# A change to a kernel

A Trainium2 kernel in raw Bass for eight cores. Each change is traced through the code before it is run; then its result is given, and at the end why.

## The inputs

From the reference program:

~~~python
D_MODEL = 1024
BATCH = 2
SEQ = 8192
DEPTH = 1
CHUNK = 64
N_LEFT_CHUNKS = 8
BAND = (N_LEFT_CHUNKS + 1) * CHUNK
MIX_WIDTH = D_MODEL
CONV_WIDTH = MIX_WIDTH // 2
ATTN_WIDTH = MIX_WIDTH - CONV_WIDTH
HEAD_DIM = 64
N_HEADS = ATTN_WIDTH // HEAD_DIM
CONV_KERNEL = 31
MAX_REL = 128
D_FF = 2816
FFN_CONV_KERNEL = 3
IN_COLS = 2 * CONV_WIDTH + 3 * ATTN_WIDTH
EPS = 1e-6
NEG_INF = -1e30
kernel_name = "chunk_causal_conformer_hybrid_block"
def setup_inputs(seed: int = 0) -> dict:
    key = jax.random.key(seed)
    ks = jax.random.split(key, 20)
    L = DEPTH
    nrm = jax.random.normal
    f32 = jnp.float32
    return {
        "x": nrm(ks[0], (BATCH, SEQ, D_MODEL), f32),
        "norm_mix_pre": 1.0 + 0.05 * nrm(ks[1], (L, D_MODEL), f32),
        "w_in": nrm(ks[2], (L, D_MODEL, IN_COLS), f32) * D_MODEL ** -0.5,
        "conv_dw_w": nrm(ks[3], (L, CONV_KERNEL, CONV_WIDTH), f32) * CONV_KERNEL ** -0.5,
        "conv_dw_b": 0.01 * nrm(ks[4], (L, CONV_WIDTH), f32),
        "conv_ln_g": 1.0 + 0.05 * nrm(ks[5], (L, CONV_WIDTH), f32),
        "conv_ln_b": 0.01 * nrm(ks[6], (L, CONV_WIDTH), f32),
        "rel_bias": 0.5 * nrm(ks[7], (L, N_HEADS, 2 * MAX_REL + 1), f32),
        "w_out": nrm(ks[8], (L, MIX_WIDTH, D_MODEL), f32) * MIX_WIDTH ** -0.5,
        "norm_mix_post": 1.0 + 0.05 * nrm(ks[9], (L, D_MODEL), f32),
        "norm_ffn_pre": 1.0 + 0.05 * nrm(ks[10], (L, D_MODEL), f32),
        "w_up": nrm(ks[11], (L, D_MODEL, 2 * D_FF), f32) * D_MODEL ** -0.5,
        "ffn_dw_w": nrm(ks[12], (L, FFN_CONV_KERNEL, 2 * D_FF), f32) * FFN_CONV_KERNEL ** -0.5,
        "ffn_dw_b": 0.01 * nrm(ks[13], (L, 2 * D_FF), f32),
        "w_down": nrm(ks[14], (L, D_FF, D_MODEL), f32) * D_FF ** -0.5,
        "norm_ffn_post": 1.0 + 0.05 * nrm(ks[15], (L, D_MODEL), f32),
    }
~~~

## The kernel

This version passes the check below. Parts that the changes do not touch are left out, as marked.

~~~python
import itertools
import numpy as np
from contextlib import ExitStack
import concourse.bass as bass
import concourse.mybir as mybir
from concourse.bass_utils import run_bass_kernel_spmd
F32 = mybir.dt.float32
BF16 = mybir.dt.bfloat16
AF = mybir.ActivationFunctionType
ALU = mybir.AluOpType
D = 1024
NT = 21
NQ = 17
OWN = 2048
DFF = 2816
EPS = 1e-6
NB = 53200
NH = 260
NO = 257
QL = 32
class Waiter:
    def __init__(self, eng):
        self.eng = eng
        self.passed = {}
    def wait_ge(self, sem, n):
        if n > 0 and self.passed.get(sem.name, 0) < n:
            self.eng.wait_ge(sem, n)
            self.passed[sem.name] = n
# ... lines 29 to 42 left out
STEPS = [(g, hp, pk) for g in range(2, 6) for hp in range(4) for pk in range(5)]
NS = len(STEPS)
NP = NS // 2
PACKS = [[(0, 0, 1), (5, 1, 3)], [(1, 0, 2), (6, 2, 2)], [(2, 0, 3), (7, 3, 1)], [(3, 0, 4)], [(4, 0, 4)]]
NEAR = [(slice(0, 3), 0, 3), (slice(1, 4), 0, 3), (slice(2, 4), 0, 2), (slice(0, 4, 3), 2, 2), (slice(0, 2), 1, 2)]
class Copy:
    def __init__(self, bank, eng, job):
        self.bank, self.eng, self.job, self.n = bank, eng, job, None
VALUES = ((0, 1), (2, 3), (4,), (5, 6, 7), (8, 9))
DVE_JOBS = (18, 20, 23, 25, 28, 30)
CENTERED = {0: [0], 1: [1], 4: [2], 6: [3], 9: [4], 11: [5], 14: [6], 16: [7]}
SCALED = {2: [0, 1], 7: [2, 3], 12: [4, 5], 17: [6, 7]}
TANH = {18: 0, 20: 1, 21: 2, 23: 3, 25: 4, 26: 5, 28: 6, 30: 7}
FIRST_OUT = {35: 0, 36: 1, 37: 2, 38: 3}
SWISH = {19: 0, 21: 1, 22: 2, 24: 3, 26: 4, 27: 5, 29: 6, 31: 7}
Z_STORE = {2: 0, 7: 1, 12: 2, 17: 3}
Z_LOAD = {4: 0, 9: 1, 14: 2, 19: 3}
# ... lines 60 to 73 left out
ORDER = list(range(5, 17)) + [4] + list(range(17, 21)) + [0, 1, 2, 3]
GROUP0 = {0: 0, 1: 4, 2: 5, 3: 9, 4: 13, 5: 17}
def plan_glu():
    out = []
    def block(g, c, h, inside=(), behind=()):
        out.extend([("gate", (g, c, h)), ("sig", (g, c, h))])
        out.extend(inside)
        out.extend([("val", (g, c, h)), ("mul", (g, c, h))])
        out.extend(behind)
    T, Q, U, C, W = [lambda i, k=k: (k, i) for k in ("tile", "square", "norm", "cast", "wqkv")]
# ... lines 84 to 113 left out
GLU = plan_glu()
BLOCK = {}
MIX = {}
# ... lines 117 to 121 left out
N_BLOCK, N_MIX = len(BLOCK), len(MIX)
def tokens(g, h):
    if g == 1:
        return 96, 32
    return (0, 512) if h is None else (256 * h, 256)
E_AT = {3: 0, 5: 1, 7: 2, 11: 3, 13: 4, 15: 5, 17: 6, 19: 7}
HALO_SCORE = {19: 0, 21: 1, 23: 2, 25: 3}
HALO_AV = {21: 0, 23: 1, 25: 2, 27: 3}
SEQ = [(H, j, iv) for H in range(2) for j in range(22) for iv in range(2)]
NRING, PF = 8, 6
def build_program():
    nc = bass.Bass("TRN2", target_bir_lowering=False)
    dr = lambda name, shape, dt=F32, kind="ExternalInput": nc.dram_tensor(name, shape, dt, kind=kind).ap()
# ... lines 135 to 151 left out
    h1s = nc.dram_tensor("h1s", [OWN, D], F32).ap()
    scr1 = nc.dram_tensor("scr1", [4, 128, 8, NH], BF16).ap()
    scr2 = nc.dram_tensor("scr2", [4, 8, 128, NO], F32).ap()
    with ExitStack() as es:
        big = es.enter_context(nc.sbuf_tensor("big", [128, NB], F32))
        PS = es.enter_context(nc.psum_tensor("ps", [128, 8, 512], F32))
        sem = lambda name: es.enter_context(nc.semaphore(name))
        sems = lambda name, n: [sem("%s%d" % (name, i)) for i in range(n)]
        def view(off, shape, dt):
            n = int(np.prod(shape))
            nb = n * (4 if dt == F32 else 2)
            assert off % 4 == 0 and nb % 4 == 0 and off + nb <= NB * 4, (off, nb)
            ap = big[:, off // 4:(off + nb) // 4]
            if dt != F32:
                ap = ap.bitcast(dt)
            if len(shape) == 2:
                ap = ap.rearrange("p (a b) -> p a b", a=shape[0])
            elif len(shape) == 3:
                ap = ap.rearrange("p (a b c) -> p a b c", a=shape[0], b=shape[1])
            return ap
        ident_f = view(0, [128], F32)
        ident_b = view(512, [128], BF16)
        smat = view(768, [128], BF16)
        gbA = view(1024, [1024], F32)
        gbB = view(5120, [1024], F32)
        cvt = view(9216, [40], F32)
        fdw = view(9600, [44, 4], F32)
        flag = view(10304, [1], F32)
        nh1 = view(10308, [1], F32)
        rden = view(10312, [8], F32)
        stat = view(10344, [448], F32)
        cols = [0]
        def newstats(n):
            i = cols[0]
            cols[0] += n
            assert cols[0] <= 448
            return [stat[:, i + k:i + k + 1] for k in range(n)]
        warm = newstats(1)[0]
        half_ln = stat[:, cols[0]:cols[0] + 8]
        cols[0] += 8
        cfar = stat[:, cols[0]:cols[0] + 8]
        cols[0] += 8
        nfar = stat[:, cols[0]:cols[0] + 8]
        cols[0] += 8
        ss1, ms1, rs1 = newstats(NT), newstats(NT), newstats(NT)
        ss2, ms2, rs2 = newstats(NQ), newstats(NQ), newstats(NQ)
        ss3, ms3, rs3 = newstats(NQ), newstats(NQ), newstats(NQ)
        ss4, ms4, rs4 = newstats(17), newstats(17), newstats(16)
        E = view(12288, [8, 4, 128], BF16)
        kT = view(28672, [4, 13 * 128], BF16)
        V1 = view(41984, [13, 8, 65], BF16)
        qT = [view(55552 + i * 4096, [4, 512], BF16) for i in range(2)]
        qh = view(63744, [4, 32], BF16)
        pT_ring = [view(o, [2, 512], BF16) for o in (64000, 66048, 68096, 200832, 203648)]
        attn_tok = view(70144, [4, 512], BF16)
        T = [view(64000 + i * 5120, [20, 16, 8], BF16) for i in range(4)]
        hin = view(84480, [4, 8, NH], BF16)
        conv_outT = view(74240, [4, OWN], BF16)
        attn_outT = view(90752, [4, OWN], BF16)
        attn_h = view(107136, [4, 32], BF16)
        conv_h = view(12264, [4, 2], BF16)
        hglu = view(108160, [4, 8, NH], BF16)
        cf = [view(108160 + i * 8320, [8, NO], F32) for i in range(4)]
        zst = [view(108160 + i * 8320, [8 * NO], F32) for i in range(4)]
        mean, var = [view(142080 + i * 1152, [NO], F32) for i in range(2)]
        cb_ring = [view(144384 + i * 1152, [2, NO], BF16) for i in range(3)]
        csq_ring = [view(147840 + i * 1152, [2, NO], BF16) for i in range(3)]
        tanh_b = [view(o, [4, NO], F32) for o in (146304, 142080)]
        near = [view(101120, [5, 256], F32), view(60032, [3, 256], F32)]
        uT = {2: view(124800, [8, 512], BF16), 1: view(132992, [8, 128], BF16), 0: view(135040, [8, 512], BF16)}
        for i in range(3):
            uT[3 + i] = view(176256 + i * 8192, [8, 512], BF16)
# ... lines 224 to 234 left out
        ones = view(60032, [128], F32)[0:1, :]
        g_row = gbB[0:1, :]
        wst = [view(o, [1024], F32) for o in (84480, 88576, 92672, 96768, 100864, 80384, 143232, 147328)]
        W_out = view(176256, [8, 1024], BF16)
# ... lines 239 to 243 left out
        W_down = view(45184, [22, 1024], BF16)
        act_T = view(90240, [22, 1024], BF16)
# ... lines 246 to 251 left out
        junkF = view(168064, [1024], BF16)
# ... lines 253 to 258 left out
        psb = lambda b: PS[:, b, :]
# ... lines 260 to 262 left out
        def tile_dst(i):
            w = ORDER[i]
            g = group_of(w)
            j = w - GROUP0[g]
            return uT[g][:, :, j * 128:(j + 1) * 128]
        d_g0, d_id, d_const, d_taps, d_gain2, d_gain3 = sem("d_g0"), sem("d_id"), sem("d_const"), sem("d_taps"), sem("d_gain2"), sem("d_gain3")
        d_x, d_wg, d_wqkv = sems("d_x", 8), sems("d_wg", 8), sem("d_wqkv")
# ... lines 270 to 276 left out
        conv_mm, sums_mm, sc_mm, av_mm, job_mm = sem("conv_mm"), sem("sums_mm"), sem("sc_mm"), sem("av_mm"), sem("job_mm")
        wo_first, wo_mm, tr2, up_mm, dn_mm = sem("wo_first"), sem("wo_mm"), sem("tr2"), sem("up_mm"), sem("dn_mm")
        warmed, sq1, cp1, sig, cpa, expE = sem("warmed"), sem("sq1"), sem("cp1"), sem("sig"), sem("cpa"), sem("expE")
        hexp, csq, lnst, pexp, tanh_s = sem("hexp"), sem("csq"), sem("lnst"), sem("pexp"), sem("tanh_s")
        sq2, sq3, cp2, xs_cp, ta_s, gelu_s, sq4 = sem("sq2"), sem("sq3"), sem("cp2"), sem("xs_cp"), sem("ta_s"), sem("gelu_s"), sem("sq4")
        ones_set, gain_cp, idb, u1, wg_cast, glu = sem("ones_set"), sem("gain_cp"), sem("idb"), sem("u1"), sem("wg_cast"), sem("glu")
        cpd, T_set, far_neg, E_mask, hmul, hrec, hnorm, hcopy = sem("cpd"), sem("T_set"), sem("far_neg"), sem("E_mask"), sem("hmul"), sem("hrec"), sem("hnorm"), sem("hcopy")
        cadd, cbf, var_s, centered, scaled, reord = sem("cadd"), sem("cbf"), sem("var_s"), sem("centered"), sem("scaled"), sem("reord")
        pmul, orec, onorm = sem("pmul"), sem("orec"), sem("onorm")
        gmul2, h1_s, u2_s, tap1, tap0, ffmul, omul, oadd = sem("gmul2"), sem("h1_s"), sem("u2_s"), sem("tap1"), sem("tap0"), sem("ffmul"), sem("omul"), sem("oadd")
        nh1_set, mean1, rstd1, vones, vflag, halved, affine = sem("nh1_set"), sem("mean1"), sem("rstd1"), sem("vones"), sem("vflag"), sem("halved"), sem("affine")
        mean2, rstd2, mean3, rstd3, mean4, rstd4, edge_s = sem("mean2"), sem("rstd2"), sem("mean3"), sem("rstd3"), sem("mean4"), sem("rstd4"), sem("edge_s")
        seq_b, count, flip = plan_projections()
        copies_b = dict(count)
        jobs = plan_attention(count)
        in_kv = {}
        for c in jobs.values():
            in_kv[c.job] = c
        of_copy = {"act": cpa, "dve": cpd}
        job_i = {}
        for g in (3, 4, 5):
            for j in range(4):
                job_i[(g, "v", j)] = len(job_i) + 1
            for c in range(4):
                job_i[(g, "k", c)] = len(job_i) + 1
                job_i[(g, "q", c)] = len(job_i) + 1
        pair = lambda i: 2 * ((i + 1) % 3)
        rows = lambda i: 128 if i else 2
        PU = [PS[:, 3 * i:3 * i + 3, :] for i in range(2)]
        PU2 = [PS[:, 2 * i:2 * i + 2, :] for i in range(3)]
        PD = PS[:, 6:8, :]
        down_bank = lambda tile: 6 if tile % 2 == 0 else 2
        h1w_count = lambda i: 16 * (i // 4 + (1 if i % 4 else 0))
        fill_cols = lambda H: (3, 0, 342) if H == 0 else (2, 2, 512)
        tail_at = {2 * k: NQ + k for k in range(7)}
        multiplied = lambda i: (wo_first, 1) if i == 1 else (wo_mm, max(i, 1))
        def copy_parts(job):
            g, kind, j = job
            if kind == "v":
                return V1[:, slot_of(GROUP0[g] + j), :, 0:64], lambda b: psb(b).rearrange("p (h d) -> p h d", h=8)
            if kind == "k":
                s = slot_of(GROUP0[g]) * 128
                n = 128 if g == 1 else 512
                return kT[:, j, s:s + n], lambda b: psb(b)[:, :n]
            if g == 1:
                return qh[:, j, :], lambda b: psb(b)[:, :QL]
            return qT[g % 2][:, j, :], lambda b: psb(b)[:, :]
        block_bank = {}
        job_bank, halo_bank, hav_bank = {}, {}, {}
        turn = itertools.cycle(range(6))
        for block in BLOCK:
            block_bank[block] = next(turn)
        for n in range(1, len(seq_b) + 1):
            job_bank[n] = next(turn)
            if n in HALO_SCORE:
                halo_bank[HALO_SCORE[n]] = [next(turn), next(turn)]
            if n in HALO_AV:
                hav_bank[HALO_AV[n]] = next(turn)
        HALO_OUT_BANK = next(turn)
        def b_copy(n, x):
            g, kind, j, _ = seq_b[n - 1]
            if (g, kind) == (0, "k"):
                return (kT[:, j, 0:384], psb(job_bank[n])[:, 128:512]) if x else (kT[:, j, 12 * 128:13 * 128], psb(job_bank[n])[:, 0:128])
            dst, src = copy_parts((g, kind, j))
            return dst, src(job_bank[n])
        def pe_program():
            pe, at = nc.tensor, Waiter(nc.tensor)
            free = {}
            ring = [0]
            def take_bank():
                b = ring[0] % 6
                ring[0] += 1
                if b in free:
                    at.wait_ge(*free[b])
                return b
            def tile_transposes(i):
                ub, pt = ubr[i % 4], psb16(6 + i % 2)
                at.wait_ge(u1, i + 1)
                at.wait_ge(idb, 1)
                at.wait_ge(cp1, i - 1)
                for k in range(8):
                    ins = pe.transpose(out=pt[:, k * 128:(k + 1) * 128], in_=ub[:, k * 128:(k + 1) * 128], identity=ident_b)
                ins.then_inc(tr1, 1)
# ... lines 360 to 431 left out
            def channel_sums(u):
                at.wait_ge(cp1, NT)
                at.wait_ge(cbf, u + 1)
                at.wait_ge(csq, 2 * u + 2)
                for j in range(2):
                    blk = 2 * u + j
                    for bank, src in ((6, cb_ring[u % 3]), (7, csq_ring[u % 3])):
                        ins = pe.matmul(psb(bank)[:, :NO], lhsT=smat, rhs=src[:, j, :], start=(blk == 0), stop=(blk == 31))
                ins.then_inc(sums_mm, 1)
# ... lines 441 to 460 left out
            def take_gen(c):
                if c.bank in held:
                    at.wait_ge(of_copy[held[c.bank].eng], held[c.bank].n)
                else:
                    at.wait_ge(csq, 32)
                held[c.bank] = c
            def job_block(c):
                g, kind, j = c.job
                take_gen(c)
                for k in range(8):
                    if kind == "v":
                        lhs, rhs = uT[g][:, k, j * 128:(j + 1) * 128], W_qkv[:, k, 1024:1536]
                    else:
                        col = j * 128 + (512 if kind == "k" else 0)
                        lhs, rhs = W_qkv[:, k, col:col + 128], uT[g][:, k, 0:512]
                    ins = pe.matmul(psb(c.bank), lhsT=lhs, rhs=rhs, start=(k == 0), stop=(k == 7))
                ins.then_inc(job_mm, 1)
            def kv_ready(g, kind, j):
                if g == 2:
                    at.wait_ge(*made[(g, kind, j)])
                else:
                    c = in_kv[(g, kind, j)]
                    at.wait_ge(of_copy[c.eng], c.n)
# ... lines 484 to 565 left out
            def ffn_transposes(i):
                m = rows(i)
                ub, pt = ub4[i % 3][0:m, :], psb16(6 + i % 2)
                if i < 2:
                    at.wait_ge(onorm, 16)
                at.wait_ge(u2_s, i + 1)
                at.wait_ge(cp2, i - 1)
                for k in range(8):
                    ins = pe.transpose(out=pt[:, k * 128:k * 128 + m], in_=ub[:, k * 128:(k + 1) * 128], identity=ident_b[0:m, 0:m])
                ins.then_inc(tr2, 1)
            for t in range(NQ):
# ... lines 577 to 580 left out
            def up_block(si):
                H, j, iv = SEQ[si]
                nv, m0, mw = fill_cols(H)
                wr = wring[si % NRING]
                at.wait_ge(d_wup[si % NRING], 16 * (si // NRING + 1))
                at.wait_ge(cp2, 9 if H == 0 else 17)
                if H == 0:
                    pu = PU[si % 2]
                    at.wait_ge(ta_s, si - 1)
                else:
                    pu = PU2[(0, 2, 1)[(si - 44) % 3]]
                    at.wait_ge(ta_s, si - 2)
                    if si == 46:
                        at.wait_ge(omul, 8)
                for k, v in [(k, v) for v in range(nv) for k in range(8)] if si < 2 else [(k, v) for k in range(8) for v in range(nv)]:
                    if si < 2 and k == 0:
                        at.wait_ge(gmul2, (15, 15, 16, 16, 17, 17)[3 * si + v])
                    c0 = 1024 * H + m0 + mw * v
                    ins = pe.matmul(pu[:, v, 0:mw], lhsT=wr[:, k, :], rhs=u2T[:, k, c0:c0 + mw], start=(k == 0), stop=(k == 7))
                ins.then_inc(up_mm, 1)
            def down_tile(tile):
                i, b = tile % 8, down_bank(tile)
                if i == 0:
                    at.wait_ge(d_wdown, 16 * 22)
                if tile == 0:
                    at.wait_ge(cp2, NQ)
                at.wait_ge(omul, tile - 1)
                for half, f in [(half, f) for f in range(22) for half in range(2)] if i == 0 else [(half, f) for half in range(2) for f in range(22)]:
                    if i == 0 and half == 0 and f >= 17:
                        at.wait_ge(ffmul, 22 * (tile // 8) + f + 1)
                    elif i == 0 and half == 0 and f == 0:
                        at.wait_ge(ffmul, 22 * (tile // 8) + 17)
                    ins = pe.matmul(psb(b + half), lhsT=act_T[:, f, i * 128:(i + 1) * 128], rhs=W_down[:, f, half * 512:(half + 1) * 512],
                                    start=(f == 0), stop=(f == 21))
                    if f == 21:
                        ins.then_inc(dn_mm, 1)
            for H in range(2):
                for si in range(44 * H, 44 * H + 44):
                    up_block(si)
                    if si in tail_at and tail_at[si] - 6 < NQ:
                        ffn_transposes(tail_at[si] - 6)
                for tile in range(8 * H, 8 * H + 8):
                    down_tile(tile)
        def act_program():
            act, at = nc.scalar, Waiter(nc.scalar)
            def square1(i):
                at.wait_ge(d_x[i % 8], 16 * (i // 8 + 1))
                at.wait_ge(sq1, i)
                act.activation(out=junk1, in_=xring[i % 8], func=AF.Square, accum_out=ss1[i]).then_inc(sq1, 1)
            def tile_copy(i):
                at.wait_ge(tr1, i + 1)
                act.copy(out=tile_dst(i), in_=psb16(6 + i % 2).rearrange("p (k t) -> p k t", k=8)).then_inc(cp1, 1)
            def sigmoid(what):
                g, c, h = what
                N, n = tokens(g, h)[1], MIX[what]
                at.wait_ge(glu_mm, BLOCK["gate", what])
                at.wait_ge(glu, n - 2)
                act.activation(out=sigr[n % 2][:, :N], in_=psb(block_bank["gate", what])[:, :N], func=AF.Sigmoid).then_inc(sig, 1)
            act.dma_start(out=g_row, in_=gvec_d[0:1, :]).then_inc(d_g0, 16)
            act.dma_start(out=ident_f, in_=ident_d).then_inc(d_id, 16)
            at.wait_ge(nh1_set, 1)
            act.activation(out=warm, in_=nh1, func=AF.Square).then_inc(warmed, 1)
            for kind, what in GLU:
                if kind == "square":
# ... lines 645 to 686 left out
            at.wait_ge(sums_mm, 16)
            act.mul(out=mean, in_=psb(6)[:, :NO], mul=1.0 / 512).then_inc(lnst, 1)
            def copy_out(c):
                dst, src = copy_parts(c.job)
                at.wait_ge(job_mm, job_i[c.job])
                g, kind, _ = c.job
                at.wait_ge(av_mm if kind == "v" else sc_mm, 20 * (g - 3))
                act.copy(out=dst, in_=src(c.bank)).then_inc(cpa, 1)
            def exp_step(s):
                at.wait_ge(sc_mm, s + 1)
                at.wait_ge(av_mm, s - 4)
                act.activation(out=pT_ring[s % 5], in_=PS[:, 2 * (s % 2):2 * (s % 2) + 2, :], func=AF.Exp, scale=0.125).then_inc(pexp, 1)
            def tanh_half(i):
                cc, q = divmod(i, 2)
                at.wait_ge(affine, cc + 1)
                at.wait_ge(scaled, 8)
                at.wait_ge(reord, (0, 0, 1, 3, 4, 6, 7, 9)[i])
                act.activation(out=tanh_b[q], in_=zst[cc].rearrange("p (r n) -> p r n", r=8)[:, 4 * q:4 * q + 4, :], func=AF.Tanh).then_inc(tanh_s, 1)
            for P in range(-1, NP):
                for s in (2 * P + 2, 2 * P + 3):
                    if s < NS:
                        exp_step(s)
                if P == -1:
                    at.wait_ge(var_s, 3)
                    act.activation(out=var, in_=var, func=AF.Ln).then_inc(lnst, 1)
                    at.wait_ge(lnst, 2)
                    act.activation(out=var, in_=var, func=AF.Exp, scale=-0.5).then_inc(lnst, 1)
                if P in jobs and jobs[P].eng == "act":
                    copy_out(jobs[P])
                if P in TANH:
                    tanh_half(TANH[P])
                if P == 30:
                    at.wait_ge(u1, NT)
                    act.dma_start(out=gbA, in_=gvec_d[2:3, :].partition_broadcast(128)).then_inc(d_gain2, 16)
                    act.dma_start(out=gbB, in_=gvec_d[1:2, :].partition_broadcast(128)).then_inc(d_gain2, 16)
            def ffn_copy(i):
                at.wait_ge(tr2, i + 1)
                ptv = psb16(6 + i % 2).rearrange("p (k t) -> p k t", k=8)
                if i >= 1:
                    act.copy(out=u2T[:, :, 2 + 128 * (i - 1):2 + 128 * i], in_=ptv).then_inc(cp2, 1)
                else:
                    act.activation(out=u2T[:, :, 0:2], in_=ptv[:, :, 0:2], func=AF.Identity, scale=flag).then_inc(cp2, 1)
            def square2(i):
                m = rows(i)
                at.wait_ge(*multiplied(i))
                at.wait_ge(sq3, i - 2)
                at.wait_ge(sq2, i)
                act.activation(out=two(junk4[0:m, :]), in_=PS[0:m, pair(i):pair(i) + 2, :], func=AF.Square, accum_out=ss2[i][0:m, :]).then_inc(sq2, 1)
            def square3(i):
                m = rows(i)
                at.wait_ge(h1_s, i + 1)
                at.wait_ge(sq2, min(i + 3, NQ))
                at.wait_ge(sq3, i)
                act.activation(out=junk4[0:m, :], in_=h1r4[i % 4][0:m, :], func=AF.Square, accum_out=ss3[i][0:m, :]).then_inc(sq3, 1)
            def out_step(t):
                if 0 <= t - 7 < NQ:
                    ffn_copy(t - 7)
                if 0 <= t - 1 < NQ - 1:
                    square2(t - 1)
                if 0 <= t - 3 < NQ:
                    square3(t - 3)
# ... lines 748 to 750 left out
            def gelu(si):
                H, j, iv = SEQ[si]
                at.wait_ge(tap0, si + 1)
                if si == 0:
                    at.wait_ge(wo_mm, NQ - 1)
                if si == 16:
                    at.wait_ge(tr2, NQ)
                    at.wait_ge(h1_s, NQ)
                    at.wait_ge(sq3, NQ)
                act.activation(out=act_T[:, j, :], in_=tA[si % 3][:, 2:1026], func=AF.Gelu_apprx_tanh).then_inc(gelu_s, 1)
            def square4(tile):
                at.wait_ge(dn_mm, 2 * tile + 2)
                at.wait_ge(sq4, tile)
                if tile == 0:
                    at.wait_ge(d_h1w[1], h1w_count(13))
                    at.wait_ge(u2_s, NQ)
                act.activation(out=junkF, in_=PS[:, down_bank(tile):down_bank(tile) + 2, :].rearrange("p a b -> p (a b)"), func=AF.Square, accum_out=ss4[tile]).then_inc(sq4, 1)
            for si, (H, j, iv) in enumerate(SEQ):
                if si == 10:
                    at.wait_ge(gmul2, NQ)
                    act.dma_start(out=gbB, in_=gvec_d[3:4, :].partition_broadcast(128)).then_inc(d_gain3, 16)
                if si == 0:
                    square2(NQ - 1)
                nv, m0, mw = fill_cols(H)
                pu = (PU[si % 2] if H == 0 else PU2[(0, 2, 1)[(si - 44) % 3]])[:, :, 0:mw]
                cbk = (22 + j) if iv else j
                ta, xs = tA[si % 3], xsb[si % 2]
                at.wait_ge(up_mm, si + 1)
                at.wait_ge(tap0, si - 1)
                at.wait_ge(edge_s, si - 1)
                act.copy(out=xs[:, m0:1026].rearrange("p (v m) -> p v m", v=nv), in_=pu).then_inc(xs_cp, 1)
                if si >= 3:
                    if SEQ[si - 3][2]:
                        at.wait_ge(ffmul, (si - 3) // 2 + 1)
                    else:
                        at.wait_ge(gelu_s, (si - 3) // 2 + 1)
                act.activation(out=ta[:, m0:1026].rearrange("p (v m) -> p v m", v=nv), in_=pu, func=AF.Identity, scale=fdw[:, cbk, 2:3],
                               bias=fdw[:, cbk, 3:4]).then_inc(ta_s, 1)
                if si in tail_at:
                    out_step(tail_at[si])
                if iv:
                    gelu(si - 1)
                if si % 44 == 43:
                    for tile in range(8 * H, 8 * H + 8):
                        if tile < 15:
                            square4(tile)
            for h in range(2):
                at.wait_ge(dn_mm, 31 + h)
                at.wait_ge(sq4, 15)
                act.activation(out=junkF[:, h * 512:(h + 1) * 512], in_=psb(down_bank(15) + h), func=AF.Square, accum_out=ss4[15 + h]).then_inc(sq4, 1)
            at.wait_ge(oadd, 17)
            act.dma_start(out=out_d[15 * 128:16 * 128, 512:1024], in_=ot[1][:, 512:1024]).then_inc(d_outl[1], 16)
        def dve_program():
            dve, at = nc.vector, Waiter(nc.vector)
            def normalise1(i):
                at.wait_ge(rstd1, i + 1)
                at.wait_ge(gain_cp, 1)
                at.wait_ge(tr1, i - 3)
                dve.scalar_tensor_tensor(out=ubr[i % 4], in0=xring[i % 8], scalar=rs1[i], in1=gbA, op0=ALU.mult, op1=ALU.mult).then_inc(u1, 1)
            def glu_mul(what):
                g, c, h = what
                (lo, N), n = tokens(g, h), MIX[what]
                n0 = 0 if g == 1 else 4 + 64 * (g - 2) + lo // 8
                at.wait_ge(sig, n)
                at.wait_ge(glu_mm, BLOCK["val", what])
                dve.tensor_tensor(out=hglu[:, c, :, n0:n0 + N // 8], in0=psb(block_bank["val", what])[:, :N].rearrange("p (n s) -> p s n", s=8),
                                  in1=sigr[n % 2][:, :N].rearrange("p (n s) -> p s n", s=8), op=ALU.mult).then_inc(glu, 1)
            dve.memset(ones, 1.0).then_inc(ones_set, 1)
            at.wait_ge(gain_mm, 1)
            dve.tensor_copy(out=two(gbA), in_=PS[:, 4:6, :]).then_inc(gain_cp, 1)
            at.wait_ge(d_id, 16)
            dve.tensor_copy(out=ident_b, in_=ident_f).then_inc(idb, 1)
            for kind, what in GLU:
                if kind == "norm":
# ... lines 825 to 830 left out
            def build_T(k):
                if k < 4:
                    at.wait_ge(d_taps, 48)
                    at.wait_ge(wg_cast, 8)
                else:
                    at.wait_ge(conv_mm, 2 * (k - 4) + 2)
                dve.tensor_tensor(out=T[k % 4], in0=wsh[:, k * 20:(k + 1) * 20, :].unsqueeze(2).to_broadcast([128, 20, 16, 8]),
                                  in1=mexp.unsqueeze(1).to_broadcast([128, 20, 16, 8]), op=ALU.mult).then_inc(T_set, 1)
            at.wait_ge(u1, NT)
            at.wait_ge(glu, N_MIX)
            for n, (g, kind, j, cs) in enumerate(seq_b, 1):
                for x, (eng, m) in enumerate(cs):
                    if eng != "dve":
# ... lines 844 to 851 left out
                if n in HALO_SCORE:
# ... lines 853 to 856 left out
                    at.wait_ge(E_mask, 2)
                    dve.tensor_tensor(out=px4[:, :, 4, :], in0=px4[:, :, 4, :], in1=ev[:, :, 0, :], op=ALU.mult).then_inc(hmul, 1)
                    at.wait_ge(expE, 2 * hp + 2)
                    dve.tensor_tensor(out=px4[:, :, 0:2, :], in0=px4[:, :, 0:2, :], in1=ev[:, :, 1:3, :], op=ALU.mult).then_inc(hmul, 1)
                if n in HALO_AV:
                    hp = HALO_AV[n]
# ... lines 863 to 867 left out
                    dve.tensor_tensor(out=htok[0:QL, 2 * hp * 64:(2 * hp + 2) * 64].rearrange("p (h d) -> p h d", h=2), in0=ov[:, :, 0:64],
                                      in1=rdh[0:QL, :].unsqueeze(2).to_broadcast([QL, 2, 64]), op=ALU.mult).then_inc(hnorm, 1)
            at.wait_ge(htr, 1)
            dve.tensor_copy(out=attn_h, in_=psb16(HALO_OUT_BANK)[:, 0:4 * QL].rearrange("p (c t) -> p c t", c=4)).then_inc(hcopy, 1)
# ... lines 872 to 874 left out
            for u in range(16):
                b, c2 = 2 * (u % 3), cf[u // 4][:, 2 * u % 8:2 * u % 8 + 2, :]
                at.wait_ge(conv_mm, u + 1)
                dve.tensor_tensor(out=c2, in0=PS[:, b:b + 2, 0:NO], in1=cvt[:, 2 * u:2 * u + 2].unsqueeze(2).to_broadcast([128, 2, NO]), op=ALU.add).then_inc(cadd, 1)
                at.wait_ge(cadd, u + 1)
                at.wait_ge(sums_mm, u - 2)
# ... lines 881 to 883 left out
            at.wait_ge(lnst, 1)
            dve.tensor_tensor(out=var, in0=mean, in1=mean, op=ALU.mult).then_inc(var_s, 1)
            at.wait_ge(var_s, 1)
            dve.scalar_tensor_tensor(out=var, in0=psb(7)[:, :NO], scalar=1.0 / 512, in1=var, op0=ALU.mult, op1=ALU.subtract).then_inc(var_s, 1)
            at.wait_ge(var_s, 2)
            dve.tensor_scalar(out=var, in0=var, scalar1=0.0, scalar2=EPS, op0=ALU.max, op1=ALU.add).then_inc(var_s, 1)
            def center(q):
                z = cf[q // 2][:, 4 * (q % 2):4 * (q % 2) + 4, :]
                dve.tensor_tensor(out=z, in0=z, in1=mean.unsqueeze(1).to_broadcast([128, 4, NO]), op=ALU.subtract).then_inc(centered, 1)
            def scale(q):
                z = cf[q // 2][:, 4 * (q % 2):4 * (q % 2) + 4, :]
                at.wait_ge(lnst, 3)
                at.wait_ge(centered, q + 1)
                dve.tensor_tensor(out=z, in0=z, in1=var.unsqueeze(1).to_broadcast([128, 4, NO]), op=ALU.mult).then_inc(scaled, 1)
            def swish(i):
                cc, q = divmod(i, 2)
                cv = conv_outT[:, cc, :].rearrange("p (n r) -> p n r", r=8)[:, :, 4 * q:4 * q + 4]
                th = tanh_b[q].rearrange("p r n -> p n r")
                y = zst[cc].rearrange("p (r n) -> p n r", r=8)[:, :, 4 * q:4 * q + 4]
                at.wait_ge(tanh_s, i + 1)
                dve.scalar_tensor_tensor(out=cv, in0=th[:, 1:NO, :], scalar=1.0, in1=y[:, 1:NO, :], op0=ALU.add, op1=ALU.mult).then_inc(reord, 1)
                if q:
                    dve.scalar_tensor_tensor(out=conv_h[:, cc, :].unsqueeze(1), in0=th[:, 0:1, 2:4], scalar=1.0, in1=y[:, 0:1, 2:4], op0=ALU.add,
                                             op1=ALU.mult).then_inc(reord, 1)
            def copy_out(c):
                dst, src = copy_parts(c.job)
                at.wait_ge(job_mm, job_i[c.job])
                g, kind, _ = c.job
                at.wait_ge(av_mm if kind == "v" else sc_mm, 20 * (g - 3))
                dve.tensor_copy(out=dst, in_=src(c.bank)).then_inc(cpd, 1)
            def out_norm(s):
                g, hp, pk = STEPS[s]
                ov = PS[:, 6:8, 0:260].rearrange("p h (n d) -> p h n d", n=4)
                rd = rden.rearrange("p (h n) -> p h n", h=2).unsqueeze(3)
                n = 4 * (g - 2) + hp
                at.wait_ge(av_mm, s + 1)
                at.wait_ge(onorm, n)
                dve.reciprocal(out=rd, in_=ov[:, :, :, 64:65]).then_inc(orec, 1)
                at.wait_ge(orec, n + 1)
                at.wait_ge(d_at[hp], 64 * (g - 2))
                dve.tensor_tensor(out=attn_tok[:, :, 2 * hp * 64:(2 * hp + 2) * 64].rearrange("p n (h d) -> p h n d", h=2), in0=ov[:, :, :, 0:64],
                                  in1=rd.to_broadcast([128, 2, 4, 64]), op=ALU.mult).then_inc(onorm, 1)
            at.wait_ge(cadd, 16)
            at.wait_ge(expE, 8)
            for P in range(-1, NP):
# ... lines 929 to 936 left out
                for s in (2 * P + 2, 2 * P + 3):
                    if s < NS:
# ... lines 939 to 942 left out
                        pb = pb[:, :, blocks_of, :]
                        dve.tensor_tensor(out=pb, in0=pb, in1=E[:, 2 * hp:2 * hp + 2, e0:e0 + ne, :], op=ALU.mult).then_inc(pmul, 1)
                if P in jobs and jobs[P].eng == "dve":
                    copy_out(jobs[P])
            out_norm(NS - 1)
            def gain_mul(i):
                m = rows(i)
                at.wait_ge(sq2, i + 1)
                at.wait_ge(d_gain2, 32)
                if i >= 5:
                    at.wait_ge(d_h1w[i % 4], h1w_count(i - 4))
                at.wait_ge(sq3, i - 3)
                at.wait_ge(u2_s, i - 3)
                dve.tensor_tensor(out=two(h1r4[i % 4][0:m, :]), in0=PS[0:m, pair(i):pair(i) + 2, :], in1=two(gbB[0:m, :]), op=ALU.mult).then_inc(gmul2, 1)
            def add_x(i):
                m = rows(i)
                h1 = h1r4[i % 4][0:m, :]
                at.wait_ge(rstd2, i + 1)
                at.wait_ge(gmul2, i + 1)
                at.wait_ge(d_xu[i % 5], 16 * (i // 5 + 1))
                dve.scalar_tensor_tensor(out=h1, in0=h1, scalar=rs2[i][0:m, :], in1=xt4[i % 5][0:m, :], op0=ALU.mult, op1=ALU.add).then_inc(h1_s, 1)
            def normalise2(i):
                m = rows(i)
                at.wait_ge(rstd3, i + 1)
                at.wait_ge(tr2, i - 2)
                dve.scalar_tensor_tensor(out=ub4[i % 3][0:m, :], in0=h1r4[i % 4][0:m, :], scalar=rs3[i][0:m, :], in1=gbA[0:m, :],
                                         op0=ALU.mult, op1=ALU.mult).then_inc(u2_s, 1)
            def out_step(t):
                if 0 <= t - 1 < NQ - 1:
                    gain_mul(t - 1)
                if 0 <= t - 2 < NQ:
                    add_x(t - 2)
                if 0 <= t - 4 < NQ:
                    normalise2(t - 4)
# ... lines 977 to 979 left out
            def ff_mul(si):
                H, j, iv = SEQ[si]
                at.wait_ge(gelu_s, 22 * H + j + 1)
                at.wait_ge(tap0, si + 1)
                dve.tensor_tensor(out=act_T[:, j, :], in0=act_T[:, j, :], in1=tA[si % 3][:, 2:1026], op=ALU.mult).then_inc(ffmul, 1)
            for si, (H, j, iv) in enumerate(SEQ):
                if si == 0:
                    gain_mul(NQ - 1)
# ... lines 988 to 992 left out
                at.wait_ge(tap0, si)
                dve.scalar_tensor_tensor(out=tB, in0=xs[:, 1:1025], scalar=fdw[:, cbk, 1:2], in1=ta[:, 2:1026], op0=ALU.mult, op1=ALU.add).then_inc(tap1, 1)
                at.wait_ge(tap1, si + 1)
                dve.scalar_tensor_tensor(out=ta[:, 2:1026], in0=xs[:, 0:1024], scalar=fdw[:, cbk, 0:1], in1=tB, op0=ALU.mult, op1=ALU.add).then_inc(tap0, 1)
                if si in tail_at:
                    out_step(tail_at[si])
                if si and SEQ[si - 1][2] and si != 44:
                    ff_mul(si - 1)
                if si % 44 == 43:
                    ff_mul(si)
                    for tile in range(8 * H, 8 * H + 7 + (H == 0)):
                        oo = ot[tile % 2]
                        at.wait_ge(rstd4, tile + 1)
                        at.wait_ge(d_gain3, 16)
                        at.wait_ge(d_out[tile % 2], 16 * (tile // 2))
                        if tile == 0:
                            at.wait_ge(d_h1w[0], h1w_count(16))
                        at.wait_ge(oadd, tile - 1)
                        dve.scalar_tensor_tensor(out=oo, in0=PS[:, down_bank(tile):down_bank(tile) + 2, :].rearrange("p a b -> p (a b)"), scalar=rs4[tile],
                                                 in1=gbB, op0=ALU.mult, op1=ALU.mult).then_inc(omul, 1)
                        at.wait_ge(omul, tile + 1)
                        at.wait_ge(d_h1r[tile % 2], 16 * (tile // 2 + 1))
                        dve.tensor_tensor(out=oo, in0=oo, in1=h1f[tile % 2], op=ALU.add).then_inc(oadd, 1)
            oo, hr, hs = ot[1], h1f[1], [slice(0, 512), slice(512, 1024)]
            at.wait_ge(d_out[1], 16 * 7)
            at.wait_ge(oadd, 14)
            for h in range(2):
                at.wait_ge(sq4, 16 + h)
                dve.tensor_tensor(out=oo[:, hs[h]], in0=psb(down_bank(15) + h), in1=gbB[:, hs[h]], op=ALU.mult).then_inc(omul, 1)
            at.wait_ge(mean4, 16)
            dve.tensor_scalar(out=ms4[16], in0=ss4[16], scalar1=1.0 / D, scalar2=ms4[15], op0=ALU.mult, op1=ALU.add).then_inc(omul, 1)
            at.wait_ge(rstd4, 16)
            at.wait_ge(omul, 17)
            at.wait_ge(d_h1r[1], 16 * 8)
            for h in range(2):
                dve.scalar_tensor_tensor(out=oo[:, hs[h]], in0=oo[:, hs[h]], scalar=rs4[15], in1=hr[:, hs[h]], op0=ALU.mult, op1=ALU.add).then_inc(oadd, 1)
        def pool_program():
            pool, at = nc.gpsimd, Waiter(nc.gpsimd)
            def rstd(ss, ms, rs, squares, means, done, i, m=128):
                at.wait_ge(squares, i + 1)
                pool.tensor_scalar(out=ms[i][0:m, :], in0=ss[i][0:m, :], scalar1=1.0 / D, scalar2=EPS, op0=ALU.mult, op1=ALU.add).then_inc(means, 1)
                at.wait_ge(nh1_set, 1)
                at.wait_ge(means, i + 1)
                pool.tensor_tensor(out=rs[i][0:m, :], in0=ms[i][0:m, :], in1=nh1[0:m, :], op=ALU.pow).then_inc(done, 1)
            pool.memset(nh1, -0.5).then_inc(nh1_set, 1)
            for kind, what in GLU:
                if kind == "square":
                    rstd(ss1, ms1, rs1, sq1, mean1, rstd1, what)
                elif kind == "wqkv":
                    pool.dma_start(out=W_qkv[:, what, :], in_=w_qkv_v[:, what, :]).then_inc(d_wqkv, 16)
                elif kind == "taps":
                    pool.dma_start(out=wsh, in_=wsh_d.rearrange("p (a b) -> p a b", b=8)).then_inc(d_taps, 16)
                    pool.dma_start(out=mexp, in_=mexp_d.rearrange("p (a b) -> p a b", b=8)).then_inc(d_taps, 16)
                    pool.dma_start(out=smat, in_=smat_d).then_inc(d_taps, 16)
            at.wait_ge(d_const, 64)
            pool.tensor_scalar(out=nfar, in0=cfar, scalar1=-1.0, scalar2=None, op0=ALU.mult).then_inc(far_neg, 1)
            at.wait_ge(u1, NT)
            at.wait_ge(tr1, NT)
            at.wait_ge(glu, N_MIX)
            pool.memset(V1[:, :, :, 64:65], 1.0).then_inc(vones, 1)
            at.wait_ge(d_const, 64)
            at.wait_ge(vones, 1)
            for a, b in ((0, 4), (12, 13)):
                pool.tensor_scalar(out=V1[:, a:b, :, 64:65], in0=V1[:, a:b, :, 64:65], scalar1=flag, scalar2=1e-30,
                                   op0=ALU.mult, op1=ALU.max).then_inc(vflag, 1)
            at.wait_ge(glu_mm, N_BLOCK)
            pool.memset(E[:, :, 0:4:3, :], 1.0).then_inc(E_mask, 1)
            at.wait_ge(E_mask, 1)
            pool.memset(E[0:64, :, 0:4:3, 64:128], 0.0).then_inc(E_mask, 1)
            pool.tensor_scalar(out=half_ln, in0=cvt[:, 32:40], scalar1=0.5, scalar2=None, op0=ALU.mult).then_inc(halved, 1)
            at.wait_ge(av_mm, 20)
            at.wait_ge(vflag, 2)
            pool.memset(V1[:, 0:4, :, 64:65], 1.0).then_inc(vones, 1)
            at.wait_ge(halved, 1)
            for cc in range(4):
                at.wait_ge(d_zld[cc], 16)
                pool.tensor_scalar(out=zst[cc], in0=zst[cc], scalar1=half_ln[:, cc:cc + 1], scalar2=half_ln[:, 4 + cc:5 + cc], op0=ALU.mult, op1=ALU.add).then_inc(affine, 1)
            at.wait_ge(job_mm, 24)
            for k in range(8):
                pool.dma_start(out=W_out[:, k, :], in_=w_out_v[:, k, :]).then_inc(d_wout, 16)
            def out_step(t):
                if 0 <= t - 1 < NQ - 1:
                    rstd(ss2, ms2, rs2, sq2, mean2, rstd2, t - 1, rows(t - 1))
                if 0 <= t - 3 < NQ:
                    rstd(ss3, ms3, rs3, sq3, mean3, rstd3, t - 3, rows(t - 3))
            def load_wup(si):
                H, j, iv = SEQ[si]
                cbk = (22 + j) if iv else j
                at.wait_ge(up_mm, si - NRING + 1)
                pool.dma_start(out=wring[si % NRING], in_=w_up_v[:, :, cbk * 128:(cbk + 1) * 128]).then_inc(d_wup[si % NRING], 16)
            for t in range(NQ):
                out_step(t)
                if t == 8:
                    at.wait_ge(reord, 12)
                    for si in range(PF):
                        load_wup(si)
            for si, (H, j, iv) in enumerate(SEQ):
                if si + PF < len(SEQ):
                    load_wup(si + PF)
                for f in range(22):
                    if 2 + f * 36 // 22 == si:
                        at.wait_ge(wo_mm, NQ - 1)
                        pool.dma_start(out=W_down[:, f, :], in_=w_down_v[:, f, :]).then_inc(d_wdown, 16)
                if si == 0:
                    rstd(ss2, ms2, rs2, sq2, mean2, rstd2, NQ - 1, rows(NQ - 1))
                cbk = (22 + j) if iv else j
                xs = xsb[si % 2]
                at.wait_ge(xs_cp, si + 1)
                if H == 0:
                    pool.tensor_copy(out=edge[:, cbk, :], in_=xs[:, 1024:1026]).then_inc(edge_s, 1)
                else:
                    at.wait_ge(tap0, si - 1)
                    at.wait_ge(edge_s, 44)
                    pool.tensor_copy(out=xs[:, 0:2], in_=edge[:, cbk, :]).then_inc(edge_s, 1)
                if si in tail_at:
                    out_step(tail_at[si])
                if si % 44 == 43:
                    for tile in range(8 * H, 8 * H + 7 + (H == 0)):
                        rstd(ss4, ms4, rs4, sq4, mean4, rstd4, tile)
            at.wait_ge(sq4, 16)
            pool.tensor_scalar(out=ms4[15], in0=ss4[15], scalar1=1.0 / D, scalar2=EPS, op0=ALU.mult, op1=ALU.add).then_inc(mean4, 1)
            at.wait_ge(omul, 18)
            pool.tensor_tensor(out=rs4[15], in0=ms4[16], in1=nh1, op=ALU.pow).then_inc(rstd4, 1)
        def sp_program():
            sp, at = nc.sync, Waiter(nc.sync)
            def load_x(i):
                w = ORDER[i]
                at.wait_ge(u1, i - 7)
                sp.dma_start(out=xring[i % 8], in_=xw[w * 128:(w + 1) * 128, :]).then_inc(d_x[i % 8], 16)
            def load_wg(i):
                sp.dma_start(out=wst[i], in_=w_glu_d[:, i * 1024:(i + 1) * 1024]).then_inc(d_wg[i], 16)
            for i in range(4):
                load_x(i)
            for i in range(6):
                load_wg(i)
            load_x(4)
            load_x(5)
            load_wg(6)
            load_wg(7)
            for i in range(6, NT):
                load_x(i)
            for c in range(4):
                at.wait_ge(glu, max(MIX[1, c, None], MIX[5, c, None]))
                sp.dma_start(out=scr1[c], in_=hglu[:, c, :, :]).then_inc(d_hst[c], 16)
                if c == 0:
                    at.wait_ge(wg_cast, 8)
                    at.wait_ge(gain_mm, 1)
# ... lines 1140 to 1143 left out
            def transpose_out(q):
                g, c = 2 + q // 4, q % 4
                at.wait_ge(onorm, q + 1)
                for n in range(4):
                    sp.dma_start_transpose(out=attn_outT[:, c, 512 * (g - 2) + 128 * n:512 * (g - 2) + 128 * (n + 1)],
                                           in_=attn_tok[:, n, c * 128:(c + 1) * 128]).then_inc(d_at[c], 16)
# ... lines 1150 to 1162 left out
            def load_x2(i):
                m = rows(i)
                src = xw[640 + 128 * (i - 1):640 + 128 * i, :] if i else xw[638:640, :]
                at.wait_ge(h1_s, i - 4)
                sp.dma_start(out=xt4[i % 5][0:m, :], in_=src).then_inc(d_xu[i % 5], 16)
            def store_h1(i):
                at.wait_ge(h1_s, i + 1)
                sp.dma_start(out=h1s[(i - 1) * 128:i * 128, :], in_=h1r4[i % 4]).then_inc(d_h1w[i % 4], 16)
# ... lines 1171 to 1200 left out
_CACHE = {}
# ... lines 1202 to 1242 left out
        lo = s - 640
# ... lines 1244 to 1260 left out
~~~

## The check

Each version is built for the chip and then run in the instruction-level simulator with its race detector on. The run must end, and the outputs must be finite and agree with the reference within bounds. A version can fail by a data race, a semaphore race, a deadlock, NaN or inf, wrong values, a read of memory that it has not written, or a refusal by the build. The simulator fills memory that was never written with NaN and refuses most reads of bytes that still belong to an earlier tile.

## Change 1, to the kernel above

~~~diff
--- before.py
+++ after.py
@@ -196,7 +196,7 @@
         ss1, ms1, rs1 = newstats(NT), newstats(NT), newstats(NT)
         ss2, ms2, rs2 = newstats(NQ), newstats(NQ), newstats(NQ)
         ss3, ms3, rs3 = newstats(NQ), newstats(NQ), newstats(NQ)
-        ss4, ms4, rs4 = newstats(17), newstats(17), newstats(16)
+        ss4, ms4, rs4 = newstats(18), newstats(17), newstats(16)
         E = view(12288, [8, 4, 128], BF16)
         kT = view(28672, [4, 13 * 128], BF16)
         V1 = view(41984, [13, 8, 65], BF16)
@@ -306,6 +306,7 @@
         PU2 = [PS[:, 2 * i:2 * i + 2, :] for i in range(3)]
         PD = PS[:, 6:8, :]
         down_bank = lambda tile: 6 if tile % 2 == 0 else 2
+        LAST = ((2, 0, 512), (3, 512, 256), (4, 768, 256))
         h1w_count = lambda i: 16 * (i // 4 + (1 if i % 4 else 0))
         fill_cols = lambda H: (3, 0, 342) if H == 0 else (2, 2, 512)
         tail_at = {2 * k: NQ + k for k in range(7)}
@@ -605,6 +606,12 @@
                 if tile == 0:
                     at.wait_ge(cp2, NQ)
                 at.wait_ge(omul, tile - 1)
+                if tile == 15:
+                    for bank, lo, n in LAST:
+                        for f in range(22):
+                            ins = pe.matmul(psb(bank)[:, :n], lhsT=act_T[:, f, i * 128:(i + 1) * 128], rhs=W_down[:, f, lo:lo + n], start=(f == 0), stop=(f == 21))
+                        ins.then_inc(dn_mm, 1)
+                    return
                 for half, f in [(half, f) for f in range(22) for half in range(2)] if i == 0 else [(half, f) for half in range(2) for f in range(22)]:
                     if i == 0 and half == 0 and f >= 17:
                         at.wait_ge(ffmul, 22 * (tile // 8) + f + 1)
@@ -794,10 +801,10 @@
                     for tile in range(8 * H, 8 * H + 8):
                         if tile < 15:
                             square4(tile)
-            for h in range(2):
-                at.wait_ge(dn_mm, 31 + h)
+            for x, (bank, lo, n) in enumerate(LAST):
+                at.wait_ge(dn_mm, 31 + x)
                 at.wait_ge(sq4, 15)
-                act.activation(out=junkF[:, h * 512:(h + 1) * 512], in_=psb(down_bank(15) + h), func=AF.Square, accum_out=ss4[15 + h]).then_inc(sq4, 1)
+                act.activation(out=junkF[:, lo:lo + n], in_=psb(bank)[:, :n], func=AF.Square, accum_out=ss4[15 + x]).then_inc(sq4, 1)
             at.wait_ge(oadd, 17)
             act.dma_start(out=out_d[15 * 128:16 * 128, 512:1024], in_=ot[1][:, 512:1024]).then_inc(d_outl[1], 16)
         def dve_program():
@@ -1016,13 +1023,11 @@
             oo, hr, hs = ot[1], h1f[1], [slice(0, 512), slice(512, 1024)]
             at.wait_ge(d_out[1], 16 * 7)
             at.wait_ge(oadd, 14)
-            for h in range(2):
-                at.wait_ge(sq4, 16 + h)
-                dve.tensor_tensor(out=oo[:, hs[h]], in0=psb(down_bank(15) + h), in1=gbB[:, hs[h]], op=ALU.mult).then_inc(omul, 1)
-            at.wait_ge(mean4, 16)
-            dve.tensor_scalar(out=ms4[16], in0=ss4[16], scalar1=1.0 / D, scalar2=ms4[15], op0=ALU.mult, op1=ALU.add).then_inc(omul, 1)
+            for x, (bank, lo, n) in enumerate(LAST):
+                at.wait_ge(dn_mm, 31 + x)
+                dve.scalar_tensor_tensor(out=oo[:, lo:lo + n], in0=psb(bank)[:, :n], scalar=32.0, in1=gbB[:, lo:lo + n], op0=ALU.mult, op1=ALU.mult).then_inc(omul, 1)
             at.wait_ge(rstd4, 16)
-            at.wait_ge(omul, 17)
+            at.wait_ge(omul, 18)
             at.wait_ge(d_h1r[1], 16 * 8)
             for h in range(2):
                 dve.scalar_tensor_tensor(out=oo[:, hs[h]], in0=oo[:, hs[h]], scalar=rs4[15], in1=hr[:, hs[h]], op0=ALU.mult, op1=ALU.add).then_inc(oadd, 1)
@@ -1110,9 +1115,15 @@
                     for tile in range(8 * H, 8 * H + 7 + (H == 0)):
                         rstd(ss4, ms4, rs4, sq4, mean4, rstd4, tile)
             at.wait_ge(sq4, 16)
-            pool.tensor_scalar(out=ms4[15], in0=ss4[15], scalar1=1.0 / D, scalar2=EPS, op0=ALU.mult, op1=ALU.add).then_inc(mean4, 1)
-            at.wait_ge(omul, 18)
-            pool.tensor_tensor(out=rs4[15], in0=ms4[16], in1=nh1, op=ALU.pow).then_inc(rstd4, 1)
+            pool.tensor_scalar(out=ms4[15], in0=ss4[15], scalar1=D * EPS, scalar2=None, op0=ALU.add).then_inc(mean4, 1)
+            at.wait_ge(sq4, 17)
+            at.wait_ge(mean4, 16)
+            pool.tensor_tensor(out=ms4[16], in0=ss4[16], in1=ms4[15], op=ALU.add).then_inc(mean4, 1)
+            at.wait_ge(sq4, 18)
+            at.wait_ge(mean4, 17)
+            pool.tensor_tensor(out=ss4[17], in0=ss4[17], in1=ms4[16], op=ALU.add).then_inc(mean4, 1)
+            at.wait_ge(mean4, 18)
+            pool.tensor_tensor(out=rs4[15], in0=ss4[17], in1=nh1, op=ALU.pow).then_inc(rstd4, 1)
         def sp_program():
             sp, at = nc.sync, Waiter(nc.sync)
             def load_x(i):
~~~

### Trace

1. Hunks in order.
 - `ss4` grows from 17 to 18 columns of `stat`.
 - `LAST` is added: (bank 2, cols 0-511), (bank 3, cols 512-767), (bank 4, cols 768-1023).
 - `down_tile(15)`: three chains of 22 matmuls into banks 2, 3 and 4, each ending in `dn_mm` +1, then `return`.
 - ACT tail: three squares into `junkF`, with `ss4[15..17]` and `sq4` +1 each.
 - DVE tail: three `scalar_tensor_tensor` multiplies by 32.0 and `gbB`, gated by `dn_mm`; the `sq4` and `mean4` waits and the `ms4[16]` operation go, and the `omul` wait becomes 18.
 - Pool tail: a chain through `ms4[15]`, `ms4[16]`, `ss4[17]` and `rs4[15]`, on `sq4` and `mean4`.

2. Stat columns. The printed allocations are 1 for `warm`, 24 for three groups of 8, 63, 51, 51, then 18 + 17 + 16 = 51, so 241 columns, well under 448. The highest indices used, `ss4[17]`, `ms4[16]` and `rs4[15]`, all exist.

3. Is bank 4 free when tile 15 writes it? For H=1 the up blocks use `PU2[(0, 2, 1)[(si - 44) % 3]]`. At si=87, 43 % 3 = 1, so PU2[2], banks 4 and 5. ACT reads them in the copy and in the `ta_s` activation. Tile 8 on PE waits `ffmul` up to 22 + 21 + 1 = 44; `ff_mul(87)` waits `tap0` 88 and `gelu_s`, and `tap0` follows the tap chain on `ta`, which ACT wrote in that activation. The copy precedes it on ACT's strict FIFO, and `xs` from it is also read by the taps. Bank 4 is therefore drained before tile 8 finishes, and tile 15 comes seven tiles later on PE. Closed.

4. Are banks 2 and 3 free? Tile 13 used them. `at.wait_ge(omul, tile - 1)` is omul >= 14, and the 14th increment is tile 13's multiply, which itself followed `rstd4` 14, hence `square4(13)`. Both readers are done. Tile 14 uses banks 6 and 7. `act_T` was complete at ffmul 44, and `W_down` was loaded under the tile 0 wait `16 * 22` and tile 8's repeat. Closed.

5. Counts.
 - `dn_mm`: tiles 0 to 14 give 30, then 31, 32, 33; both tails wait 31 + x for x = 0, 1, 2.
 - `sq4`: 15, then 16, 17, 18; Pool waits exactly these.
 - `mean4`: fifteen `rstd` calls give 15, then 16, 17, 18; the waits 16, 17, 18 match.
 - `omul`: DVE's loop for H=1 is range(8, 15), so 15 in all; the three multiplies give 16, 17, 18, and 18 is waited on.
 - `oadd`: 15 + 2 = 17, as ACT's store expects.
 - `rstd4`: 15, then 16.

 The last Pool operation formerly waited `omul` 18; now it waits only Pool's own chain, and DVE then waits `rstd4` 16. No cycle arises. The left-out SP lines may wait on some of these, but no printed line conflicts.

6. Arithmetic. Pool forms S0 + D·EPS, adds S1, then S2, then takes the power -0.5. That is 1 / (32·sqrt(mean + EPS)), since D = 1024. DVE multiplies by 32.0, so `oo * rs4[15]` equals value · gain · rstd. Each partial sum is waited for before it is read, and each Pool result is waited for through `mean4`. Writing `ss4[17]` in place follows ACT's increment 18. Values are right.

7. Operands. Each DVE multiply has one PSUM input, one SBUF tensor and an SBUF output, which is legal. Pool touches only `stat` and `nh1`, all SBUF. Matmul widths 512, 256 and 256 stay within one bank each. `junkF` slices are disjoint, and `square4(14)` is covered by `sq4` 15. `oo` is free through `d_out[1]` 112 and `oadd` 14. `gbB` was covered by the earlier `d_gain3` wait. The second-stage reads of `oo` follow `omul` 18.

8. What else went with the removed waits? The old DVE loop had `at.wait_ge(sq4, 16 + h)` before it read bank 2 + h, so ACT's square of that bank was complete first. The new DVE line is `at.wait_ge(dn_mm, 31 + x)`, and ACT's is also `at.wait_ge(dn_mm, 31 + x)`. Does anything else order the two reads of `psb(bank)[:, :n]`? ACT's other wait is `sq4` 15; DVE's others are `d_out[1]`, `oadd` 14 and its own previous operations. None involves `sq4` 16 to 18 or `omul` 16 to 18. For x = 0, DVE has finished tile 14 or is about to, ACT has finished `square4(14)`, and both are released by the 22nd matmul into bank 2. The same holds for bank 3 at 32 and bank 4 at 33.

9. Does a pair of reads matter? As plain bytes, two reads need no order. The Trainium skill's PSUM page says otherwise for the bank: two engines on one bank × quadrant at once raise `PSUM_COLLISION`, ScalarE read with VectorE read included, and colliding readers mostly get wrong data. Both instructions span all 128 partitions, so all four quadrants meet. The printed neighbours keep these reads apart: `gain_mul` waits `sq2` i + 1 before it reads the bank pair that `square2(i)` read, and the ordinary `omul` waits `rstd4`, which follows `sq4`. The old tail's `sq4` wait served the same end, since `oo` itself needed no statistic at that point.

10. Are the two reads likely to overlap? PE spends 22 matmuls per piece, several microseconds for the 512-wide one, so for the later pieces at least both engines are normally idle and waiting on the same semaphore. Their reads of a few hundred columns start nearly together. No semaphore path excludes it on any schedule.

11. Weighing. Counts, arithmetic, operand legality and the reuse of banks 2, 3 and 4 all close. What stays open is ACT's square against DVE's multiply on each of the three banks, unordered and released by the same increment. The forecast is a reported PSUM bank conflict between the two engines; the residual doubt is whether the detector counts two reads as a conflict.

Verdict before the run: it fails with a data race (chance of passing: 27 in 100).

### Result

The version failed with a data race.

~~~text
PsumBankConflict: PSUM bank conflict (core 0): Activation READ(ps) and the earlier DVE READ(ps) both use PSUM bank 2, partitions 0-31, and nothing orders them: the earlier instruction is DVE instruction #581 and engine Activation is only synchronized with DVE instructions through #577.
Prior Instruction I-8782 : DVE TensorScalarPtr out=[dt.float32@big_set+40992:[[53200, 128], [1, 512]]] in=[dt.float32@ps_set+1024:[[4096, 128], [1, 512]], 32, dt.float32@big_set+1280:[[53200, 128], [1, 512]]] op0=AluOpType.mult reverse0=False op1=AluOpType.mult reverse1=False apply_transpose=False is_tensor_scalar_addr=False is_scalar_tensor_tensor=True is_tensor_tensor_scan=False negate_second_output=False  update:S[omul]++1
Current Instruction I-7272 : ACT Activation out=[dt.bfloat16@big_set+84032:[[106400, 128], [1, 512]], dt.float32@big_set+2791:[[53200, 128], [1, 1]]] in=[dt.float32@ps_set+1024:[[4096, 128], [1, 512]], 0, 1, 0] func=ActivationFunctionType.Square  update:S[sq4]++1
~~~

## Trying a fix

Step 8 found this. The message's DVE #581 is the `x = 0` multiply, and I-7272 is the square into `ss4[15]`; both read bank 2 after `dn_mm` 31. Waiting on `sq4` 16 + x in the DVE loop orders all three banks.

~~~diff
--- before.py
+++ after.py
@@ -1025,5 +1025,5 @@
             at.wait_ge(oadd, 14)
             for x, (bank, lo, n) in enumerate(LAST):
-                at.wait_ge(dn_mm, 31 + x)
+                at.wait_ge(sq4, 16 + x)
                 dve.scalar_tensor_tensor(out=oo[:, lo:lo + n], in0=psb(bank)[:, :n], scalar=32.0, in1=gbB[:, lo:lo + n], op0=ALU.mult, op1=ALU.mult).then_inc(omul, 1)
             at.wait_ge(rstd4, 16)
~~~

Each multiply now follows the square of its bank, and that square follows `dn_mm` 31 + x, so the matmuls stay ordered too. ACT's squares wait on neither `omul` nor `rstd4`, so no cycle forms, and `sq4` reaches 18. The column split, the factor 32.0 and the Pool chain remain. The residual risk is a second fault that the first one hid, likely only in left-out lines. Chance of passing: 90 in 100.

The patched version passed the check.

The run confirms that `sq4` 16 + x orders the reads on all three banks and shows no second fault; the patched version was not run on a chip. The patch cures the fault and keeps the column split, the factor 32.0 and the Pool chain. It gives up the overlap of DVE's multiply with ACT's square of the same bank. The forecast's remark on left-out lines was a guess, and no fault showed there.

## Why change 1 failed

The deciding rule, from the Trainium skill's PSUM page, is that two engines may not use one bank × quadrant at once, two reads included. Before the change, `at.wait_ge(sq4, 16 + h)` ahead of each DVE read protected these lines. A chip would be harmed if the reads overlap: that page measures `PSUM_COLLISION` and mostly wrong data. This kernel on a chip: not run.

The trace in hindsight. The forecast was right. Steps 8 and 9 decided it, and both hold: the shared `dn_mm` wait, then the bank rule for two reads.

The doubt in step 11, whether two reads count as a conflict, is settled: the message reports READ against READ. Step 5 left SP's waits open because those lines are left out; the patched version ran to its end, so their counts are met.

To carry over. When a change removes or replaces a wait, check that something still orders every two accesses of different engines to one PSUM bank × quadrant, a read against a read included, since unordered accesses may overlap and collide.
